# A change to a kernel

A Trainium2 kernel in raw Bass. Each change is traced through the code before it is run; then its result is given, and at the end why.

## The inputs

From the reference program:

~~~python
D_MODEL = 1024
BATCH = 1
SEQ = 128
DEPTH = 2
DEC_BATCH = 1
DEC_SEQ = 256
PAST_LEN = 128
GRID_W = 64
N_AB = (DEPTH + 1) // 2
N_C = DEPTH // 2
EPS = 1e-6
RW_HEADS = 8
RW_HEAD = 64
RW_DIM = RW_HEADS * RW_HEAD
W_LORA = 64
A_LORA = 64
G_LORA = 128
LNX_EPS = 64e-5
RW_IN = 3 * RW_DIM + W_LORA + A_LORA + G_LORA
RW_SPLITS = (RW_DIM, 2 * RW_DIM, 3 * RW_DIM, 3 * RW_DIM + W_LORA, 3 * RW_DIM + W_LORA + A_LORA)
MLA_HEADS = 4
QK_NOPE = 128
QK_ROPE = 64
QK_HEAD = QK_NOPE + QK_ROPE
V_HEAD = 128
Q_LORA = 256
KV_LORA = 128
MLA_DIM = MLA_HEADS * V_HEAD
MLA_IN = Q_LORA + KV_LORA + QK_ROPE
AB_IN = RW_IN + MLA_IN
ROPE_THETA = 10000.0
Q_BLOCK = 128
HY_SHORT = 3
HY_BANDS = 16
HY_EMB = 1 + 2 * HY_BANDS
HY_HIDDEN = 64
HY_TARGET = 1e-2
HY_FAST = 0.3
HY_SLOW = 1.5
PEER_KEYS = 128
PEER_N = PEER_KEYS * PEER_KEYS
PEER_HEADS = 8
PEER_DKEY = 256
PEER_TOPK = 16
TOKEN_BLOCK = 128
kernel_name = 'rwkv7_mla_hyena_peer_prefix_diffusion_step'
~~~

The reference program's inputs, by name, type and shape:

~~~text
x_prompt: float32 [1, 128, 1024]
x_sample: float32 [1, 256, 1024]
state_rwkv_fwd: float32 [1, 1, 8, 64, 64]
state_rwkv_bwd: float32 [1, 1, 8, 64, 64]
cache_mla_ckv: float32 [1, 1, 128, 128]
cache_mla_kpe: float32 [1, 1, 128, 64]
c: float32 [1, 1024]
c_ctx: float32 [1024]
norm_g: float32 [2, 2, 1024]
w_mod: float32 [2, 1024, 6144]
b_mod: float32 [2, 6144]
ab_w_in: float32 [1, 1024, 2240]
rw_mu: float32 [1, 1792]
rw_w0: float32 [1, 2, 512]
rw_w2: float32 [1, 2, 64, 512]
rw_a0: float32 [1, 2, 512]
rw_a2: float32 [1, 2, 64, 512]
rw_g2: float32 [1, 128, 512]
rw_k_k: float32 [1, 512]
rw_k_a: float32 [1, 512]
rw_r_k: float32 [1, 8, 64]
rw_lnx_g: float32 [1, 512]
rw_lnx_b: float32 [1, 512]
mla_q_norm: float32 [1, 256]
mla_q_up: float32 [1, 256, 768]
mla_kv_norm: float32 [1, 128]
mla_kv_up: float32 [1, 128, 1024]
mla_qn: float32 [1, 192]
mla_kn: float32 [1, 192]
ab_w_out: float32 [1, 1024, 1024]
hy_w_in: float32 [1, 1024, 3072]
hy_b_in: float32 [1, 3072]
hy_conv_w: float32 [1, 3, 3072]
hy_conv_b: float32 [1, 3072]
hy_f_w1: float32 [1, 33, 64]
hy_f_b1: float32 [1, 64]
hy_f_w2: float32 [1, 64, 64]
hy_f_b2: float32 [1, 64]
hy_f_w3: float32 [1, 64, 2048]
hy_f_freq: float32 [1, 64]
hy_bias: float32 [1, 1024]
hy_w_out: float32 [1, 1024, 1024]
peer_w_q: float32 [2, 1024, 2048]
peer_keys: float32 [2, 8, 2, 128, 128]
peer_u: float32 [2, 16384, 1024]
peer_v: float32 [2, 16384, 1024]
~~~

## The kernel

This version passes the check below. Parts that the changes do not touch are left out, as marked.

~~~python
from contextlib import ExitStack
from itertools import zip_longest
import numpy as np
import concourse.bass as bass
from concourse import mybir
F32 = mybir.dt.float32
U32 = mybir.dt.uint32
BF16 = mybir.dt.bfloat16
F32R = mybir.dt.float32r
ALU = mybir.AluOpType
ACT = mybir.ActivationFunctionType
AX = mybir.AxisListType
P = 128
D = 1024
KD = D // P
TILES = 3
T = TILES * P
# ... lines 18 to 20 left out
PAIRS = HEADS // 2
CH = 64
NCH = T // CH
MLA_HEADS = 4
QK = 192
KEYTILES = 4
SLOT = 4096
RING = 3
TOPK = 16
SIDES = 16
SLICE = 16
# ... lines 32 to 34 left out
BLOCKS = SLICE // STEPS
BUILD = 8
# ... lines 37 to 43 stand in the diff
JOB = {}
# ... lines 45 to 51 stand in the diff
for _j in range(N_JOBS):
    _uv = [_j - JOB[("uv", _l)] for _l in range(2) if 0 <= _j - JOB[("uv", _l)] < UVJOBS]
    _slot = _uv[0] % UVRING if _uv else _j % RING
    _same = [_i for _i in range(_j) if SLOT_OF[_i] == _slot]
    SLOT_OF.append(_slot)
# ... lines 57 to 66 stand in the diff
          ("norm1b", 6, 1), ("wk1", 28, 1), ("sel1", 1, 3), ("hot1", 6, 1), ("gate1b", (6, 7, 14, 15), 1)]
def plan_banks():
    used, first, groups = [0] * 8, {}, {}
    for stage, gs, n in STAGES:
        first[stage], groups[stage] = list(used), range(gs) if isinstance(gs, int) else gs
        for q in groups[stage]:
            used[q % 8] += n
    return first, groups
FIRST, GROUPS = plan_banks()
def use_of(stage, q, i=0):
    same = [g for g in GROUPS[stage] if g % 8 == q % 8]
    before = FIRST[stage][q % 8] + same.index(q)
# ... lines 79 to 90 left out
for _name, _n in [("mu", 14), ("k_k", 4), ("k_a", 4), ("r_k", 4), ("w0", 8), ("a0", 8), ("g", 32), ("b_mod", 96),
                  ("b_in", 24), ("conv_w", 72), ("conv_b", 24), ("bias", 8), ("f_b1", 1), ("f_b2", 1), ("freq", 1),
                  ("cond", 16)]:
# ... lines 94 to 97 left out
def build(nc, io):
    with ExitStack() as ctx:
        def sb(name, shape, dt=F32):
            return ctx.enter_context(nc.sbuf_tensor(name, shape, dt))
        sems = {}
        def s(name):
            if name not in sems:
                sems[name] = ctx.enter_context(nc.semaphore(name))
            return sems[name]
        ring = sb("ring", [P, RING, SLOT])
        x = sb("x", [P, TILES, D])
        cols = sb("cols", [P, N_COLS])
        modc = sb("modc", [P, 2, 48, 2])
        gsc = sb("gsc", [P, KD, 2])
        condT = sb("condT", [P, KD, 2])
        ident = sb("ident", [P, P])
        stacked = sb("stacked", [P, CH])
        iota = sb("iota", [P, P])
        rep16 = sb("rep16", [P, P * BUILD], BF16)
        ones = sb("ones", [P, P])
        headones = sb("headones", [P, P])
# ... lines 119 to 124 stand in the diff
        s0 = shared[0:64, 3072:4096].rearrange("v (d h k) -> v d h k", d=2, h=HEADS)
        scanmask = shared[:, 4096:4480]
# ... lines 127 to 130 left out
        with nc.sbuf_tensor("arena", [P, 27648], F32) as arena, nc.sbuf_tensor("hT", [P, KD, T], F32) as hT:
            pass
        wd = sb("wd", [P, 2, T, SLICE])
        xs = sb("xs", [P, 2, KD, T], F32R)
        us = sb("us", [P, 2, 2, D], F32R)
        vs = sb("vs", [P, 2, 2, D], F32R)
        gs = sb("gs", [P, 2, 2, T], F32R)
        ohA = sb("ohA", [P, 2, P, BUILD], BF16)
        ohE = sb("ohE", [P, SLICE, BUILD], BF16)
        ohB = sb("ohB", [P, 2, 3, SLICE, BUILD], BF16)
        psum = ctx.enter_context(nc.psum_tensor("psum", [P, 8, 512], F32))
        def area(off, *shape):
            n = 1
            for d in shape:
                n *= d
            assert off + n <= 27648, (off, shape)
            a = arena[:, off:off + n]
            if len(shape) == 1:
                return a
            names = "abcd"[:len(shape)]
            return a.rearrange("p (%s) -> p %s" % (" ".join(names), " ".join(names)),
                               **{names[k]: shape[k] for k in range(len(shape) - 1)})
        rkv = area(0, 12, T)
# ... lines 154 to 162 left out
        q = area(mla0 + 4160, 3, MLA_HEADS, QK)
        kx = area(mla0 + 6464, KEYTILES, MLA_HEADS, QK)
        vx = area(mla0 + 9536, KEYTILES, MLA_HEADS, P)
        qTn = area(mla0 + 11584, MLA_HEADS, T)
        qTr = area(mla0 + 13120, MLA_HEADS, T)
        kTn = area(mla0 + 14656, MLA_HEADS, 4 * P)
        kTr = area(mla0 + 16704, MLA_HEADS, 4 * P)
# ... lines 170 to 172 left out
        rows = area(mla0 + 18752, N_ROWS)
        rope = area(mla0 + 19520, 2, 2, 32)
# ... lines 175 to 181 stand in the diff
        cumx = area(23808, PAIRS, T)
        lr = area(25344, PAIRS, T)
        tr0 = 19200
        flat = ring[:, 0:2, :].rearrange("p s n -> p (s n)")
        assert [SLOT_OF[j] for j in SCRATCH] == [0, 1]
        def transients(base, sa):
            m = [base[:, 2560 + 512 * n:3072 + 512 * n] for n in range(10)]
            return [base[:, 0:2560].rearrange("p (n m c) -> p n m c", n=5, m=PAIRS)] + m + [
                base[:, 7680:7936], base[:, 7936:8192], sa]
# ... lines 191 to 197 stand in the diff
        ysq = area(tr0 + 2048, NCH, PAIRS, CH)
        zexp = area(tr0 + 3584, 2, PAIRS, P)
        vtok = area(tr0 + 4608, NCH, PAIRS, CH)
# ... lines 201 to 231 left out
        oh = area(17152, HEADS, TOPK, TOPK)
# ... lines 233 to 238 stand in the diff
        def landed(eng, job):
            eng.wait_ge(s("landed%d" % SLOT_OF[job]), 16 * LANDING[job])
        def bank_free(eng, stage, g, i=0):
            u = use_of(stage, g, i)
            if not (isinstance(u, int) and u == 0):
                eng.wait_ge(s("bank_free%d" % (g % 8)), u)
            return psum[:, g % 8, :]
        def bank_full(eng, stage, g, i=0):
            eng.wait_ge(s("bank_full%d" % (g % 8)), use_of(stage, g, i) + 1)
            return psum[:, g % 8, :]
        def full(ins, g):
            ins.then_inc(s("bank_full%d" % (g % 8)), 1)
        def copied(eng, stage, g, i=0):
            eng.wait_ge(s("bank_free%d" % (g % 8)), use_of(stage, g, i) + 1)
        def free(ins, g):
            ins.then_inc(s("bank_free%d" % (g % 8)), 1)
# ... lines 255 to 265 left out
        def tell(eng, ins, name, value):
            ins.then_inc(s(name), 1)
            eng.wait_ge(s(name), value)
# ... lines 269 to 303 left out
        def _(sp):
            for ap, src in [(x[:, 0, :], io["x_prompt"][0]),
# ... lines 306 to 309 left out
                sp.dma_start(ap, src).then_inc(s("inputs"), 16)
            def job_load(j, k, used):
                if used is not None:
                    sp.wait_ge(s("slot_used"), used)
# ... lines 314 to 325 left out
            for l in range(2):
                first = JOB[("uv", l)]
# ... lines 328 to 333 left out
        def _(pool):
            bank_full(pool, "norm0", 5)
            for ap, src in [(masks, io["masks"]), (rows, io["rows"].to_broadcast([P, N_ROWS])),
# ... lines 337 to 341 left out
                pool.dma_start(ap, src).then_inc(s("mixer_params"), 16)
# ... lines 343 to 361 left out
            pool.wait_ge(s("scan_done"), 1)
# ... lines 363 to 371 left out
        def _(pe):
# ... lines 373 to 381 stand in the diff
                    for k in range(KD):
                        ins = mm(b[0:2, :], condT[:, k, :], w[:, k, :], start=k == 0, stop=k == KD - 1)
                        if k == 0 and job > 0:
                            hand_back(ins)
                    full(ins, n)
                def columns(n):
# ... lines 388 to 395 stand in the diff
                    if n > 0:
                        columns(n - 1)
                columns(3)
            def norm_transposes(stage):
                for t in range(TILES):
                    pe.wait_ge(s("normed"), NORM_NO[stage] * TILES + t + 1)
                    for h in range(2):
                        b = bank_free(pe, stage, 2 * t + h)
                        for k in range(4):
                            ins = nc.tensor.transpose(b[:, k * P:(k + 1) * P],
                                                      (xn, xn2)[t % 2][:, (4 * h + k) * P:(4 * h + k + 1) * P], ident[:])
                            if stage != "norm1" and t == 0 and h == 0 and k == 0:
                                hand_back(ins)
                        full(ins, 2 * t + h)
# ... lines 410 to 423 left out
            def out_product(l):
                for j in range(2):
                    job = JOB[("out", l)] + j
                    landed(pe, job)
                    w = slot(job).rearrange("p (k n) -> p k n", k=KD)
                    for t in range(TILES):
                        token_product("out%d" % l, 3 * j + t, w, 512, t, back=j == 1 and t == 0)
            def gate_rows(stage, l):
                pe.wait_ge(s("gate_cols"), GATE_NO[stage] + 1)
                for c in range(2):
                    for h in range(2):
                        g = GROUPS[stage][2 * c + h]
                        b = bank_free(pe, stage, g)
                        for k in range(4):
                            ins = mm(b[:, k * P:(k + 1) * P], gate_bc[:, 8 * c + 4 * h + k, :], ident[:],
                                     start=True, stop=True)
                            if (c, h, k) == (0, 0, 0) and (stage[-1] == "b" or stage == "gate1"):
                                hand_back(ins)
# ... lines 442 to 449 stand in the diff
            for j in range(4):
                job = JOB[("in", 0)] + j
                landed(pe, job)
                w = slot(job).rearrange("p (k n) -> p k n", k=KD)
                for m in range(4 if j < 3 else 2):
                    feature_product("in0", 4 * j + m, w, slice(m * P, (m + 1) * P), back=j > 0 and m == 0)
            job = JOB[("in", 0)] + 4
            landed(pe, job)
            for t in range(TILES):
                token_product("in0", 14 + t, slot(job).rearrange("p (k n) -> p k n", k=KD), 448, t, back=t == 0)
            small = slot(JOB[("small", 0)])
            q_up = small[:, 0:1536].rearrange("p (k n) -> p k n", k=2)
            kv_up = small[:, 1536:2560]
            w2a2 = small[:, 2560:3584].rearrange("p (d n) -> p d n", d=2)
            g2 = small[:, 3584:4096]
# ... lines 465 to 502 left out
            for h in range(MLA_HEADS):
# ... lines 504 to 506 left out
                for t in range(TILES):
                    keys = slice(0, P) if t == 0 else slice(P, 4 * P)
# ... lines 509 to 535 left out
            for d in range(2):
                for part in range(2):
                    for m in range(PAIRS):
                        g = 8 * d + 4 * part + m
                        b = bank_free(pe, "lora", g)
                        full(mm(b[:, 0:T], w2a2[:, d, m * P:(m + 1) * P], lora_rhs[:, part, :],
                                start=True, stop=True), g)
            for m in range(PAIRS):
                b = bank_free(pe, "lora", 16 + m)
                full(mm(b[:, 0:T], g2[:, m * P:(m + 1) * P], gd, start=True, stop=True), 16 + m)
            pe.wait_ge(s("mixer_params"), 16 * 8)
            for d in range(2):
                for h in range(2):
                    b = bank_free(pe, "state_in", 2 * d + h)
                    for n in range(2):
                        m = 2 * h + n
# ... lines 552 to 567 stand in the diff
                S = ST[:, 0 if stage == "scanp" else 1, d]
                def pairs(g, lhsT, rhs, n=P):
                    b = bank_free(pe, stage, sg(d, g), i)
                    for m in range(PAIRS):
                        ins = mm(b[:, m * n:(m + 1) * n], lhsT(m), rhs(m), start=True, stop=True)
                    full(ins, sg(d, g))
# ... lines 574 to 627 left out
                for m in range(PAIRS):
# ... lines 629 to 631 left out
                    ins = mm(o, RbT[:, m * P:(m + 1) * P], SA[:, m * CH:(m + 1) * CH], start=False, stop=True)
                full(ins, sg(d, 24))
                b = bank_free(pe, stage, sg(d, 25), i)
                for m in range(PAIRS):
                    o = b[:, m * CH:(m + 1) * CH]
                    mm(o, ktok[:, m * P:(m + 1) * P], Vt[:, m * CH:(m + 1) * CH], start=True, stop=False)
                    ins = mm(o, btok[:, m * P:(m + 1) * P], SA[:, m * CH:(m + 1) * CH], start=False, stop=True)
                full(ins, sg(d, 25))
# ... lines 640 to 643 left out
            for d in range(2):
                pe.wait_ge(s("state_ready%d" % d), 3)
                b = bank_free(pe, "state_out", d)
                for m in range(PAIRS):
                    ins = nc.tensor.transpose(b[0:64, m * P:(m + 1) * P], ST[:, 0, d, m, :], ident[:])
# ... lines 649 to 660 stand in the diff
            gate_rows("gate0", 0)
            for g in range(NCH, 2 * NCH):
                copied(pe, "yT", g)
            copied(pe, "att", 5, MLA_HEADS - 1)
            out_product(0)
            def peer(l):
# ... lines 667 to 670 left out
                for j in range(4):
                    job = JOB[("wq", l)] + j
                    landed(pe, job)
                    w = slot(job).rearrange("p (k n) -> p k n", k=KD)
                    for m in range(4):
                        feature_product("wk%d" % l, WQ[4 * j + m], w, slice(m * P, (m + 1) * P), back=m == 0)
                        if m == 0 and j > 0:
                            key_products(l, j - 1)
# ... lines 679 to 685 stand in the diff
                        ins = nc.tensor.transpose(b[:, n * P:(n + 1) * P], pick[:, n, :], ident[:])
                        if n == 0 and t == (TILES - 1, 0)[l]:
                            hand_back(ins)
                    full(ins, SELG[l])
# ... lines 690 to 694 left out
            def key_products(l, g):
                copied(pe, "wk%d" % l, WQ[4 * g + 2])
                copied(pe, "wk%d" % l, WQ[4 * g + 3])
                for t in range(TILES):
                    b = bank_free(pe, "wk%d" % l, KEYG[t][g])
                    for k in range(4):
                        side = 4 * g + k
                        ins = mm(b[:, k * P:(k + 1) * P], qT[:, side, t * P:(t + 1) * P], subkeys[:, side, :],
                                 start=True, stop=True)
                    full(ins, KEYG[t][g])
            def hot(l):
# ... lines 706 to 715 left out
                def products(out, a, b, start, stop, used=False):
                    for n, (ka, kb) in enumerate(((0, 0), (0, 1), (1, 0))):
                        ins = mm(out, a[ka], b[kb], start=start and n == 0, stop=stop and n == 2,
                                 skip_group_check=True)
                        if used and n == 0:
                            ins.then_inc(s("slot_used"), 1)
# ... lines 722 to 781 left out
            for j in range(6):
                job = JOB[("in", 1)] + j
# ... lines 784 to 860 left out
        def _(dve):
# ... lines 862 to 865 left out
            def rms(ss, n, count, eps=EPS):
                a = stat[:, ss:ss + n]
                V.tensor_scalar(a, a, 1.0 / count, eps, ALU.mult, ALU.add).then_inc(s("to_root"), 1)
# ... lines 869 to 891 left out
            def add_out(stage, gate, order):
                for n in (1, 3):
                    copied(dve, gate, GROUPS[gate][n])
                for g, t, h in order:
# ... lines 896 to 902 left out
                    ins = V.tensor_tensor(xs, xs, tmp, ALU.add)
                    if g == 5:
                        x_new[0] += 1
                        tell(dve, ins, "x_new", x_new[0])
# ... lines 907 to 909 left out
            L(V.memset(ones[:], 1.0))
            dve.wait_ge(s("cond_sig"), 1)
            cond = cols[:, COLS["cond"]:COLS["cond"] + 16].rearrange("p (k c) -> p k c", k=KD)
# ... lines 913 to 919 stand in the diff
            mu = cols[:, COLS["mu"]:COLS["mu"] + 14]
            L(V.tensor_scalar(stat[:, 32:46], mu, 0.5, None, ALU.mult))
            L(V.tensor_scalar(stat[:, 46:60], mu, -1.0, 1.0, ALU.mult, ALU.add))
            for g in range(14):
                dst = rkv[:, g, :] if g < 12 else (wdad, gd)[g - 12]
                pd = pad[:, g % 2, :]
                dve.wait_ge(s("bank_free%d" % (g % 8)), use_of("in0", g) + 1)
                L(V.tensor_tensor(padt[:, 1:386], pd[:, 0:385], pd[:, 2:387], ALU.add))
                L(V.tensor_scalar(padt[:, 1:386], padt[:, 1:386], stat[:, 32 + g:33 + g], None, ALU.mult))
                om = stat[:, 46 + g:47 + g]
                L(V.scalar_tensor_tensor(dst[:, 0:P], pd[:, 1:129], om, padt[:, 1:129], ALU.mult, ALU.add))
                tell(dve, V.scalar_tensor_tensor(dst[:, P:T], pd[:, 130:386], om, padt[:, 130:386], ALU.mult, ALU.add),
# ... lines 932 to 1012 left out
            for d in range(2):
                for m in range(PAIRS):
                    copied(dve, "lora", 8 * d + m)
                    copied(dve, "lora", 8 * d + 4 + m)
                L(V.tensor_scalar(ld, ld, decay, None, ALU.mult))
                for m in range(PAIRS):
                    L(V.tensor_tensor_scan(cum[:, m, :], scanmask, ld[:, m, :], 0.0, ALU.mult, ALU.add))
                tell(dve, V.tensor_tensor(cumx, cum, ld, ALU.subtract), "cums", d + 1)
                dve.wait_ge(s("decays"), d + 1)
                tr, ta, tb, tk = (tilde[:, 4 * d + n] for n in range(4))
                L(V.tensor_tensor(tr, tr, rkv[:, 0:4, :], ALU.mult))
# ... lines 1024 to 1027 left out
                for m in range(PAIRS):
                    L(V.tensor_scalar(lr[:, m, :], lr[:, m, :], -1.0, col("k_a", m), ALU.add, ALU.mult))
                kd = cum
# ... lines 1031 to 1046 stand in the diff
                b = bank_full(dve, "state_in", g)
                free(V.tensor_copy(ST[:, 1, d, 2 * h:2 * h + 2, :], b[:, 0:2 * CH].rearrange("p (m c) -> p m c", m=2)), g)
                copied(dve, "state_in", g)
# ... lines 1050 to 1064 stand in the diff
                c = chunk
                def expand(n):
                    src = tilde[:, 4 * d + n]
                    L(V.tensor_copy(ex[0:64, n, :, 0:CH], src[0:64, :, bass.ts(c, CH)]))
                    V.tensor_copy(ex[64:P, n, :, CH:P], src[64:P, :, bass.ts(c, CH)]).then_inc(s("expanded%d" % d), 1)
# ... lines 1070 to 1079 left out
                eye = head_bc(ident[:], P, PAIRS)
# ... lines 1081 to 1086 left out
                V.tensor_tensor(blocks(TT), blocks(TT), eye, ALU.add).then_inc(s("t_ready%d" % d), 1)
# ... lines 1088 to 1092 left out
                for lev in range(1, 6):
# ... lines 1094 to 1103 left out
                    V.tensor_copy(stat[:, 62:63], ones[:, 0:1]).then_inc(s("t_ready%d" % d), 1)
# ... lines 1105 to 1112 left out
                ins = V.tensor_tensor(Sf, Sf, b[:, 0:256], ALU.add)
# ... lines 1114 to 1117 left out
                else:
                    ins = V.tensor_copy(stat[:, 61:62], ones[:, 0:1])
# ... lines 1120 to 1125 left out
            with dve.Fori(0, 4) as i:
                back = dve.snap(5 - i)
                enter(i * per + (c0 + 2 * per))
# ... lines 1129 to 1134 stand in the diff
            n = NCH * PAIRS
            mean, var = stat[:, 0:n], stat[:, n:2 * n]
            L(V.tensor_reduce(mean, yr, AX.X, ALU.add))
# ... lines 1138 to 1140 left out
            L(V.tensor_reduce(var, ysr, AX.X, ALU.add))
            rms(n, n, CH, LNX_EPS)
            L(V.tensor_tensor(ycr, ycr, bc(var, CH), ALU.mult))
# ... lines 1144 to 1156 stand in the diff
                free(V.tensor_tensor(vtok[:, c], b[:, 0:256].rearrange("p (m v) -> p m v", m=PAIRS), cf, ALU.mult), c)
# ... lines 1158 to 1169 stand in the diff
                norm("norm%db" % l, l, 1)
                for g, t in [(g, t) for g in range(4) for t in range(TILES)]:
# ... lines 1172 to 1239 left out
                def dense(g, tok, par):
                    dve.wait_ge(s("w_ready"), g + 1)
                    V.tensor_reduce(wd[:, par, bass.ds(tok, BUILD), :], psum[:, 7, 0:3 * SLICE * BUILD].rearrange(
                        "p (t m n) -> p t n m", t=BUILD, m=3), AX.X, ALU.add).then_inc(s("w_copied"), 1)
                def step(lin, sl, j, u, par, where):
# ... lines 1245 to 1248 left out
                    if build:
                        first = sl(SLICE * BUILD, SLICE * BUILD)
# ... lines 1251 to 1310 left out
            V.tensor_copy(stat[:, 62:63], ones[:, 0:1]).then_inc(s("slot_used"), 1)
            dve.wait_ge(s("slot_used"), JOB[("in", 1)] + 6)
# ... lines 1313 to 1377 left out
            V.tensor_copy(stat[:, 62:63], ones[:, 0:1]).then_inc(s("y_done"), 1)
        @block.scalar
        def _(act):
# ... lines 1381 to 1387 left out
            def norm(stage, l, part):
# ... lines 1389 to 1395 left out
                tell(act, ins, "x_squares", no + 1)
                root(0, 3)
                act.wait_ge(s("gsc_ready"), no + 1)
                for t in range(TILES):
                    c = 0 if t == 0 else 1
                    for h in range(2):
                        b = bank_full(act, stage, 2 * t + h)
                        for j in range(4):
                            k = 4 * h + j
# ... lines 1405 to 1420 stand in the diff
                    row(n)
                    if n > 0:
                        columns(n - 1)
                columns(3)
            def gate_rows(stage):
                for c in range(2):
                    for h in range(2):
                        g = GROUPS[stage][2 * c + h]
                        b = bank_full(act, stage, g)
                        free(A(gate_row[:, c, 512 * h:512 * h + 512], b, ACT.Copy), g)
# ... lines 1431 to 1440 stand in the diff
                if g >= 2:
                    act.wait_ge(s("shifted"), g - 1)
                b = bank_full(act, "in0", g)
                L(A(pad[:, g % 2, 1:129], b[:, 0:P], ACT.Copy))
                free(A(pad[:, g % 2, 130:386], b[:, P:T], ACT.Copy), g)
            for t in range(TILES):
                b = bank_full(act, "in0", 14 + t)
                free(A(mla[:, t, :], b[:, 0:448], ACT.Copy), 14 + t)
# ... lines 1449 to 1476 left out
            for h in range(MLA_HEADS):
                if h > 0:
                    bank_full(act, "att", 4, h - 1)
                for t, (o, n) in enumerate(((0, 1), (1, 3), (4, 3))):
# ... lines 1481 to 1487 left out
                    A(stat[:, 60:61], ones[:, 0:1], ACT.Copy).then_inc(s("exps"), 1)
# ... lines 1489 to 1495 left out
            A(lora_rhs[64:P, 1, :], wdad[64:P, :], ACT.Copy).then_inc(s("lora_in"), 1)
# ... lines 1497 to 1500 left out
            for d in range(2):
                if d == 0:
                    act.wait_ge(s("kk_ready"), 1)
                else:
                    act.wait_ge(s("dir_done"), 1)
                for part, (dst, name) in enumerate(((ld, "w0"), (lr, "a0"))):
                    for m in range(PAIRS):
                        g = 8 * d + 4 * part + m
                        b = bank_full(act, "lora", g)
# ... lines 1510 to 1515 left out
                for n, (dst, src, sign) in enumerate((((tr, cum, 1.0), (ta, cumx, 1.0), (tb, cum, -1.0)),
                                                      ((tr, cumx, -1.0), (ta, cum, -1.0), (tb, cumx, 1.0)))[d]):
                    ins = A(dst, src, ACT.Exp, scale=sign)
# ... lines 1519 to 1528 stand in the diff
                    L(A(ex[0:64, n, :, 0:CH], src[0:64, :, bass.ts(chunk, CH)], ACT.Copy))
                    A(ex[64:P, n, :, CH:P], src[64:P, :, bass.ts(chunk, CH)], ACT.Copy).then_inc(s("expanded%d" % d), 1)
                yield
                for g, dst in ((1, NT), (5, ktok), (6, btok), (7, Vt)):
                    b = bank_full(act, stage, sg(d, g), i)
                    free(A(dst, b[:, 0:dst.shape[1]], ACT.Copy), sg(d, g))
                g = 8
                for lev in range(1, 6):
                    yield
                    b = bank_full(act, stage, sg(d, g), i)
                    free(A(Pm, b, ACT.Copy), sg(d, g))
                    g += 3
                for g, dst in ((22, Xt), (23, SA)):
                    yield
                    b = bank_full(act, stage, sg(d, g), i)
                    free(A(dst, b[:, 0:256], ACT.Copy), sg(d, g))
# ... lines 1545 to 1551 left out
            for d in range(2):
                b = bank_full(act, "state_out", d)
                free(A(s0[:, d].rearrange("v h k -> v (h k)"), b[0:64, :], ACT.Copy), d)
                copied(act, "state_out", d)
                A(stat[:, 60:61], ones[:, 0:1], ACT.Copy).then_inc(s("state_copied"), 1)
                act.wait_ge(s("state_copied"), d + 1)
            with act.Fori(0, 4) as i:
                back = act.snap(5 - i)
# ... lines 1560 to 1566 stand in the diff
                landed(act, JOB[("keys", l)])
                A(subkeys.rearrange("p a n -> p (a n)"), slot(JOB[("keys", l)])[:, 0:2048],
                  ACT.Copy).then_inc(s("subkeys_in"), 1)
                def scores(g):
                    for t in range(TILES):
                        b = bank_full(act, "wk%d" % l, KEYG[t][g])
                        free(A(sc[:, 4 * g:4 * g + 4, t, :], blocks(b), ACT.Copy), KEYG[t][g])
                for g in range(16):
                    b = bank_full(act, "wk%d" % l, WQ[g])
                    free(A(qT[:, g, :], b[:, 0:T], ACT.Copy), WQ[g])
                    if g > 0 and g % 4 == 0:
                        scores(g // 4 - 1)
# ... lines 1579 to 1585 stand in the diff
                    free(A(sel[:, 0:3, t * P:(t + 1) * P], b[:, 0:384].rearrange("p (n c) -> p n c", n=3), ACT.Copy),
                         SELG[l])
                j0 = JOB[("uv", l)]
                c0 = P * l
                A(xs[:, 0], hT[:], ACT.Copy).then_inc(s("x_hi"), 1)
                def u_part(u):
                    A(us[:, u % 2, 0, :], table(j0, u)[0], ACT.Copy).then_inc(s("u_hi"), 1)
                def step(lin, sl, j, u, par, where):
                    n = lin(STEPS, c0 + u)
                    if where != "end":
                        if u % 2 == 1:
                            job = j0 + (u + 1) // 2
                            act.wait_ge(s("landed%d" % SLOT_OF[job]), lin(16, 16 * LANDING[job]))
# ... lines 1599 to 1601 left out
                    A(vs[:, u % 2, 0, :], table(j0, u)[1], ACT.Copy).then_inc(s("v_hi"), 1)
                    act.wait_ge(s("h_ready"), n + 1)
                    at_least(act, "g_made", n - 1)
                    A(gel[:, u % 2, :], psum[:, 6, 0:T], ACT.Gelu_apprx_tanh).then_inc(s("gelu_done"), 1)
                    act.wait_ge(s("g_made"), n + 1)
                    A(gs[:, u % 2, 0, :], gw[:, u % 2, :], ACT.Copy).then_inc(s("g_hi"), 1)
                landed(act, j0)
                u_part(0)
                def first_dense(g, tok, par):
                    act.wait_ge(s("w_ready"), g + 1)
                    A(wd[:, 0, bass.ds(tok, BUILD), :], psum[:, 6 + par, 0:SLICE * BUILD].rearrange(
                        "p (t n) -> p t n", t=BUILD), ACT.Copy).then_inc(s("w_copied"), 1)
# ... lines 1614 to 1649 left out
def weight_jobs(w):
    n = -(-w.shape[1] // 512)
    out = np.zeros((n, P, KD, 512), np.float32)
    for j in range(n):
        part = w[:, 512 * j:512 * (j + 1)]
        out[j, :, :, :part.shape[1]] = part.reshape(KD, P, -1).transpose(1, 0, 2)
    return out.reshape(n, P, SLOT)
# ... lines 1657 to 1686 left out
    for L, o in ((P, 0), (2 * P, P)):
# ... lines 1688 to 1694 left out
def scan_masks():
    j, t = np.arange(P)[:, None] % CH, np.arange(P)[None, :] % CH
    out = []
    for d in range(2):
        for lev in range(6):
# ... lines 1700 to 1703 left out
            out.append(m)
    out += [j < t, j <= t, j > t, j >= t]
    return np.stack(out, 1).astype(np.float32)
def fill(n):
    return np.zeros((P, n), np.float32)
def kernel(**inputs):
# ... lines 1710 to 1712 left out
    f = np.float32
    zpos, window = hyena_constants()
# ... lines 1715 to 1721 stand in the diff
            small[:, 0:1536] = a["mla_q_up"][0].reshape(2, P, 768).transpose(1, 0, 2).reshape(P, 1536)
            small[:, 1536:2560] = a["mla_kv_up"][0]
# ... lines 1724 to 1730 stand in the diff
            win[:, 0:3072] = window.reshape(P, 3072)
            flt[0:64, 0:2048] = a["hy_f_w3"][0]
# ... lines 1733 to 1741 left out
            jobs += [win[None], flt[None], dft[None], weight_jobs(a["hy_w_out"][0])]
        keys = fill(SLOT)
        keys[:, 0:2048] = a["peer_keys"][l].reshape(SIDES, P, P).transpose(2, 0, 1).reshape(P, 2048)
        jobs += [keys[None], weight_jobs(a["peer_w_q"][l])]
# ... lines 1746 to 1800 left out
~~~

## The check

Each version is built for the chip and then run in the instruction-level simulator with its race detector on. The run must end, and the outputs must be finite and agree with the reference within bounds. A version can fail by a data race, a semaphore race, a deadlock, NaN or inf, wrong values, a read of memory that it has not written, or a refusal by the build. The simulator fills memory that was never written with NaN and refuses most reads of bytes that still belong to an earlier tile.

## Change 1, to the kernel above

~~~diff
--- before.py
+++ after.py
@@ -37,7 +37,8 @@
 PER_STEP = T // BUILD // SLICE
 NG = T // BUILD
 UVJOBS = 64
-JOB_COUNTS = [[("mod", 12), ("in", 5), ("small", 1), ("scratch", 2), ("out", 2), ("keys", 1), ("wq", 4), ("mod1", 12),
+JOB_COUNTS = [[("mod", 4), ("in", 5), ("small", 1), ("mod0b", 8), ("scratch", 2), ("out", 2), ("keys", 1), ("wq", 4),
+               ("mod1", 12),
                ("uv", UVJOBS)],
               [("in", 6), ("window", 1), ("filter", 1), ("dft", 1), ("out", 2), ("keys", 1),
                ("wq", 4), ("uv", UVJOBS)]]
@@ -45,7 +46,7 @@
 N_JOBS = 0
 for _l, _jobs in enumerate(JOB_COUNTS):
     for _name, _n in _jobs:
-        JOB[("mod", 1) if _name == "mod1" else (_name, _l)] = N_JOBS
+        JOB[{"mod": "mod0", "mod1": "sel0"}.get(_name, _name), _l] = N_JOBS
         N_JOBS += _n
 SLOT_OF, BEFORE, LANDING = [], [], []
 SCRATCH = [JOB[("scratch", 0)], JOB[("scratch", 0)] + 1]
@@ -57,10 +58,10 @@
     BEFORE.append(_same[-1] if _same else -1)
     LANDING.append(len([_i for _i in _same if _i not in SCRATCH]) + 1)
 SCAN_GROUPS = tuple(sorted(8 * (_g // 4) + 4 * _d + _g % 4 for _d in range(2) for _g in range(26)))
-STAGES = [("mod0", 8, 3), ("norm0", 6, 1), ("in0", 17, 1), ("qkvT", 3, 1), ("up", 14, 1), ("headT", 16, 1),
-          ("att", 6, MLA_HEADS), ("knorm", 4, 1), ("lora", 20, 1), ("state_in", 4, 1), ("coef", 1, 1),
+STAGES = [("mod0", 8, 1), ("norm0", 6, 1), ("in0", 17, 1), ("qkvT", 3, 1), ("up", 14, 1), ("headT", 16, 1),
+          ("att", 6, MLA_HEADS), ("knorm", 4, 1), ("lora", 20, 1), ("state_in", 4, 1), ("mod0b", 8, 2),
           ("scanp", SCAN_GROUPS, 2), ("state_out", 2, 1), ("scans", SCAN_GROUPS, 4),
-          ("yT", 12, 1), ("gate0", 4, 1), ("out0", 6, 1), ("norm0b", 6, 1), ("wk0", 28, 1),
+          ("coef", (6,), 1), ("yT", 12, 1), ("gate0", 4, 1), ("out0", 6, 1), ("norm0b", 6, 1), ("wk0", 28, 1),
           ("sel0", 9, 3), ("hot0", 6, 1), ("gate0b", (6, 7, 14, 15), 1),
           ("norm1", 6, 1), ("in1", 24, 1), ("hid", 2, 1), ("filt", 12, 1), ("norm_f", 4, 1),
           ("filtF", 12, 1), ("zT", 6, 1), ("zF", 12, 1), ("conv", 8, 1), ("gate1", 4, 1), ("out1", 6, 1),
@@ -119,6 +120,7 @@
         stat = sb("stat", [P, 64])
         elast = sb("elast", [P, 2, PAIRS, NCH])
         coef = sb("coef", [P, PAIRS, NCH])
+        row2 = sb("row2", [P, 512])
         shared = sb("shared", [P, 4480])
         masks = shared[:, 0:2048].rearrange("p (m c) -> p m c", m=16)
         ST = shared[:, 2048:3072].rearrange("p (s d m v) -> p s d m v", s=2, d=2, m=PAIRS)
@@ -175,7 +177,7 @@
         rtmp = area(mla0 + 19648, 4, 2, MLA_HEADS, 32)
         assert mla0 + 19648 + 1024 <= 27648
         tilde = area(5376, 8, PAIRS, T)
-        gateT = area(17664, PAIRS, T)
+        ksum = area(17664, PAIRS, T)
         kk = area(19200, PAIRS, T)
         ld = area(20736, PAIRS, T)
         cum = area(22272, PAIRS, T)
@@ -191,7 +193,7 @@
         scan_mem = [transients(arena[:, tr0:tr0 + 8192], area(tr0 + 8192, 256)), transients(flat, area(4608, 256))]
         y = area(1536, NCH, PAIRS, CH)
         lora_rhs = area(26880, 2, T)
-        bexp = area(26880, 2, P)
+        bexp = row2[:, 0:256].rearrange("p (b n) -> p b n", b=2)
         bonus_w = area(0, PAIRS, T)
         lnx = area(tr0, 2, PAIRS, CH)
         yc = area(tr0 + 512, NCH, PAIRS, CH)
@@ -233,6 +235,8 @@
         pick = area(19200, 3, P)
         subkeys = area(20480, SIDES, P)
         modrow = area(22528, 2, 512)
+        MODROW = {"mod0": (modrow[:, 0], modrow[:, 1]), "sel0": (modrow[:, 0], modrow[:, 1]),
+                  "mod0b": (area(26880, 512), row2[:])}
         block = ctx.enter_context(nc.Block())
         def slot(job):
             return ring[:, SLOT_OF[job], :]
@@ -373,9 +377,9 @@
             mm = nc.tensor.matmul
             def hand_back(ins, jobs=1):
                 ins.then_inc(s("slot_used"), jobs)
-            def adaln_jobs(l, stage, i):
+            def adaln_jobs(stage, i):
                 def row(n):
-                    job = JOB[("mod", l)] + 4 * i + n
+                    job = JOB[(stage, 0)] + 4 * i + n
                     w = slot(job).rearrange("p (k n) -> p k n", k=KD)
                     landed(pe, job)
                     b = bank_free(pe, stage, n, i)
@@ -388,8 +392,10 @@
                     copied(pe, stage, n, i)
                     b = bank_free(pe, stage, 4 + n, i)
                     for m in range(4):
-                        ins = nc.tensor.transpose(b[:, 2 * m:2 * m + 2], modrow[0:2, n % 2, m * P:(m + 1) * P],
-                                                  ident[0:2, 0:2])
+                        ins = nc.tensor.transpose(b[:, 2 * m:2 * m + 2],
+                                                  MODROW[stage][n % 2][0:2, m * P:(m + 1) * P], ident[0:2, 0:2])
+                        if (stage, i, n, m) == ("mod0b", 1, 3, 0):
+                            hand_back(ins)
                     full(ins, 4 + n)
                 for n in range(4):
                     row(n)
@@ -442,8 +448,7 @@
                         full(ins, g)
             pe.wait_ge(s("inputs"), 16 * 8)
             pe.wait_ge(s("cond_ready"), 1)
-            for i in range(3):
-                adaln_jobs(0, "mod0", i)
+            adaln_jobs("mod0", 0)
             norm_transposes("norm0")
             copied(pe, "norm0", 4)
             copied(pe, "norm0", 5)
@@ -552,16 +557,9 @@
                         ins = nc.tensor.transpose(b[:, n * 64:(n + 1) * 64],
                                                   s0[:, d, 2 * m:2 * m + 2, :].rearrange("v h k -> v (h k)"),
                                                   ident[0:64, 0:64])
-                        if (d, h, n) == (0, 0, 0):
-                            hand_back(ins)
                     full(ins, 2 * d + h)
-            b = bank_free(pe, "coef", 0)
-            for n in range(PAIRS * NCH):
-                pe.wait_ge(s("bonus_exp"), n + 1)
-                ins = mm(b[:, n:n + 1], bexp[:, n % 2, :], ones[:, 0:1], start=True, stop=True)
-                if n < PAIRS * NCH - 1:
-                    ins.then_inc(s("bonus_mm"), 1)
-            full(ins, 0)
+            for i in range(2):
+                adaln_jobs("mod0b", i)
             def scan_item(stage, i, d, base):
                 ex, NT, NTm, Tm, TT, Pm, KT, RkT, RbT, ktok, btok, Vt, Xt, SA = scan_mem[d]
                 r_, a_, b_, k_, v_ = (ex[:, n] for n in range(5))
@@ -649,12 +647,19 @@
                 full(ins, d)
             with pe.Fori(0, 4) as i:
                 both(scan_item("scans", i, d, 2) for d in range(2))
+            b = bank_free(pe, "coef", 6)
+            for n in range(PAIRS * NCH):
+                pe.wait_ge(s("bonus_exp"), n + 1)
+                ins = mm(b[:, n:n + 1], bexp[:, n % 2, :], ones[:, 0:1], start=True, stop=True)
+                if n < PAIRS * NCH - 1:
+                    ins.then_inc(s("bonus_mm"), 1)
+            full(ins, 6)
             for part, name in enumerate(("vexp_ready", "yexp_ready")):
                 for c in range(NCH):
                     pe.wait_ge(s(name), c + 1)
                     b = bank_free(pe, "yT", NCH * part + c)
                     for m in range(PAIRS):
-                        ins = mm(b[:, m * CH:(m + 1) * CH], zexp[:, part, m, :], stacked[:], start=True, stop=True)
+                        ins = mm(b[:, m * CH:(m + 1) * CH], zexp[:, c % 2, m, :], stacked[:], start=True, stop=True)
                         if (part, c, m) == (0, 0, 0):
                             hand_back(ins, len(SCRATCH))
                     full(ins, NCH * part + c)
@@ -679,7 +684,7 @@
                 key_products(l, 3)
                 for t in range(TILES):
                     if l == 0:
-                        adaln_jobs(1, "sel0", t)
+                        adaln_jobs("sel0", t)
                     pe.wait_ge(s("picked%d" % l), t + 1)
                     b = bank_free(pe, "sel%d" % l, SELG[l], t)
                     for n in range(3):
@@ -913,7 +918,7 @@
             tell(dve, V.tensor_tensor(condT[:], condT[:], cond, ALU.mult), "cond_ready", 1)
             L(V.tensor_copy(rep16.rearrange("p (n t) -> p n t", t=BUILD), bc(iota[:], BUILD)))
             for n in range(4, 8):
-                copied(dve, "mod0", n, 2)
+                copied(dve, "mod0", n)
             norm("norm0", 0, 0)
             bank_full(dve, "norm0", 5)
             tell(dve, V.memset(pad, 0.0), "pad_zero", 1)
@@ -1031,16 +1036,15 @@
                 L(V.scalar_tensor_tensor(kd, lr, 1.0, rkv[:, 4:8, :], ALU.add, ALU.mult))
                 L(V.tensor_tensor(tk, tk, kd, ALU.mult))
                 if d == 0:
-                    tell(dve, V.tensor_copy(gateT, kd), "dir_done", 1)
+                    tell(dve, V.tensor_copy(ksum, kd), "dir_done", 1)
                 else:
-                    L(V.tensor_tensor(gateT, gateT, kd, ALU.add))
-            L(V.tensor_tensor(bonus_w, gateT, rkv[:, 0:4, :], ALU.mult))
-            L(V.memset(bexp, 0.0))
+                    L(V.tensor_tensor(ksum, ksum, kd, ALU.add))
+            L(V.tensor_tensor(bonus_w, ksum, rkv[:, 0:4, :], ALU.mult))
             for m in range(PAIRS):
                 ins = V.tensor_scalar(bonus_w[:, m, :], bonus_w[:, m, :], col("r_k", m), None, ALU.mult)
                 if m < PAIRS - 1:
                     L(ins)
-            tell(dve, ins, "gate_free", 1)
+            L(ins)
             L(V.memset(ST[:, 0], 0.0))
             for g in range(4):
                 d, h = g // 2, g % 2
@@ -1050,15 +1054,6 @@
             L(V.memset(y, 0.0))
             for d in range(2):
                 tell(dve, V.memset(scan_mem[d][0], 0.0), "state_ready%d" % d, 1)
-            for n in range(PAIRS * NCH):
-                m, c = n // NCH, n % NCH
-                if n >= 2:
-                    dve.wait_ge(s("bonus_mm"), n - 1)
-                L(V.tensor_copy(bexp[0:64, n % 2, 0:CH], bonus_w[0:64, m, c * CH:(c + 1) * CH]))
-                tell(dve, V.tensor_copy(bexp[64:P, n % 2, CH:P], bonus_w[64:P, m, c * CH:(c + 1) * CH]), "bonus_exp", n + 1)
-            b = bank_full(dve, "coef", 0)
-            free(V.tensor_copy(coef[:].rearrange("p m c -> p (m c)"), b[:, 0:PAIRS * NCH]), 0)
-            copied(dve, "coef", 0)
             def scan_item(stage, i, d, base, chunk, seq):
                 ex, NT, NTm, Tm, TT, Pm, KT, RkT, RbT, ktok, btok, Vt, Xt, SA = scan_mem[d]
                 S = ST[:, seq, d]
@@ -1129,6 +1124,7 @@
                 both(scan_item("scans", i, d, 2, (i + 2, back)[d], 1) for d in range(2))
             enter(c0 + 6 * per)
             bank_full(dve, "scans", sg(1, 25), 3)
+            L(V.memset(bexp, 0.0))
             tell(dve, V.memset(zexp, 0.0), "scan_done", 1)
             yr = y.rearrange("p c m v -> p (c m) v")
             ycr, ysr = (a.rearrange("p c m v -> p (c m) v") for a in (yc, ysq))
@@ -1144,13 +1140,9 @@
             dve.wait_ge(s("lnx_loaded"), 16 * 4)
             for m, op in ((0, ALU.mult), (1, ALU.add)):
                 L(V.tensor_tensor(yc, yc, lnx[:, m].unsqueeze(1).to_broadcast([P, NCH, PAIRS, CH]), op))
-            def expand_z(part, src, c, name):
-                if c > 0:
-                    bank_full(dve, "yT", NCH * part + c - 1)
-                L(V.tensor_copy(zexp[0:64, part, :, 0:CH], src(0)))
-                tell(dve, V.tensor_copy(zexp[64:P, part, :, CH:P], src(1)), name, c + 1)
-            for c in range(NCH):
-                expand_z(0, lambda h, c=c: rkv[64 * h:64 * h + 64, 8:12, c * CH:(c + 1) * CH], c, "vexp_ready")
+            bank_full(dve, "coef", 6)
+            free(V.tensor_copy(coef[:].rearrange("p m c -> p (m c)"), psum[:, 6, 0:PAIRS * NCH]), 6)
+            copied(dve, "coef", 6)
             for c in range(NCH):
                 b = bank_full(dve, "yT", c)
                 cf = coef[:, :, c:c + 1].to_broadcast([P, PAIRS, CH])
@@ -1158,12 +1150,21 @@
                 copied(dve, "yT", c)
                 L(V.tensor_tensor(yc[:, c], yc[:, c], vtok[:, c], ALU.add))
             copied(dve, "lora", 19)
+            def expand_y(c):
+                if c > 1:
+                    bank_full(dve, "yT", NCH + c - 2)
+                L(V.tensor_copy(zexp[0:64, c % 2, :, 0:CH], yc[0:64, c]))
+                tell(dve, V.tensor_copy(zexp[64:P, c % 2, :, CH:P], yc[64:P, c]), "yexp_ready", c + 1)
+            expand_y(0)
             for c in range(NCH):
-                expand_z(1, lambda h, c=c: yc[64 * h:64 * h + 64, c], c, "yexp_ready")
+                if c < NCH - 1:
+                    expand_y(c + 1)
                 g = NCH + c
                 b = bank_full(dve, "yT", g)
                 free(V.tensor_tensor(hT[:, 0:4, c * CH:(c + 1) * CH], b[:, 0:256].rearrange("p (m v) -> p m v", m=PAIRS),
-                                     gateT[:, :, c * CH:(c + 1) * CH], ALU.mult), g)
+                                     hT[:, 0:4, c * CH:(c + 1) * CH], ALU.mult), g)
+            for n in range(4, 8):
+                copied(dve, "mod0b", n, 1)
             gate_columns("gate0", 0, 2)
             add_out("out0", "gate0", [(3 * j + t, t, j) for j in range(2) for t in range(TILES)])
             def peer(l):
@@ -1405,16 +1406,16 @@
                             ins = A(hT[:, k, t * P:(t + 1) * P], b[:, j * P:(j + 1) * P], ACT.Identity,
                                     bias=modc[:, l, 24 * part + k, c:c + 1], scale=gsc[:, k, c:c + 1])
                         free(ins, 2 * t + h)
-            def adaln_jobs(l, stage, i):
+            def adaln_jobs(l, stage, i, first):
                 def row(n):
                     if n > 1:
                         bank_full(act, stage, 2 + n, i)
                     b = bank_full(act, stage, n, i)
-                    free(A(modrow[0:2, n % 2, :], b[0:2, :], ACT.Copy), n)
+                    free(A(MODROW[stage][n % 2][0:2, :], b[0:2, :], ACT.Copy), n)
                 def columns(n):
                     b = bank_full(act, stage, 4 + n, i)
                     for m in range(4):
-                        j = 16 * i + 4 * n + m
+                        j = 4 * (first + n) + m
                         ins = A(modc[:, l, j, :], b[:, 2 * m:2 * m + 2], ACT.Identity, bias=col("b_mod", 48 * l + j))
                     free(ins, 4 + n)
                 for n in range(4):
@@ -1431,10 +1432,7 @@
             act.wait_ge(s("inputs"), 16 * 8)
             cond = cols[:, COLS["cond"]:COLS["cond"] + 16].rearrange("p (k c) -> p k c", k=KD)
             A(condT[:], cond, ACT.Sigmoid).then_inc(s("cond_sig"), 1)
-            for i in range(3):
-                if i > 0:
-                    bank_full(act, "mod0", 7, i - 1)
-                adaln_jobs(0, "mod0", i)
+            adaln_jobs(0, "mod0", 0, 0)
             norm("norm0", 0, 0)
             act.wait_ge(s("pad_zero"), 1)
             for g in range(14):
@@ -1519,10 +1517,13 @@
                     if n < 2:
                         L(ins)
                 tell(act, ins, "decays", d + 1)
-            act.wait_ge(s("gate_free"), 1)
             for m in range(PAIRS):
                 b = bank_full(act, "lora", 16 + m)
-                free(A(gateT[:, m, :], b[:, 0:T], ACT.Copy), 16 + m)
+                free(A(hT[:, m, :], b[:, 0:T], ACT.Copy), 16 + m)
+            for i in range(2):
+                if i > 0:
+                    bank_full(act, "mod0b", 7, i - 1)
+                adaln_jobs(0, "mod0b", i, 4 + 4 * i)
             def scan_item(stage, i, d, base, chunk):
                 ex, NT, NTm, Tm, TT, Pm, KT, RkT, RbT, ktok, btok, Vt, Xt, SA = scan_mem[d]
                 for n, src in ((3, tilde[:, 4 * d + 3]), (4, rkv[:, 8:12, :])):
@@ -1560,7 +1561,23 @@
                 enter(i * per + (c0 + 2 * per))
                 both(scan_item("scans", i, d, 2, (i + 2, back)[d]) for d in range(2))
             enter(c0 + 6 * per)
+            act.wait_ge(s("scan_done"), 1)
+            for n in range(PAIRS * NCH):
+                m, c = n // NCH, n % NCH
+                if n >= 2:
+                    act.wait_ge(s("bonus_mm"), n - 1)
+                L(A(bexp[0:64, n % 2, 0:CH], bonus_w[0:64, m, c * CH:(c + 1) * CH], ACT.Copy))
+                A(bexp[64:P, n % 2, CH:P], bonus_w[64:P, m, c * CH:(c + 1) * CH], ACT.Copy).then_inc(s("bonus_exp"), 1)
             root(24, 24)
+            for c in range(NCH):
+                if c > 1:
+                    bank_full(act, "yT", c - 2)
+                for h in range(2):
+                    ins = A(zexp[64 * h:64 * h + 64, c % 2, :, CH * h:CH * h + CH],
+                            rkv[64 * h:64 * h + 64, 8:12, c * CH:(c + 1) * CH], ACT.Copy)
+                    if h == 0:
+                        L(ins)
+                ins.then_inc(s("vexp_ready"), 1)
             gate_rows("gate0")
             def peer(l):
                 norm("norm%db" % l, l, 1)
@@ -1579,7 +1596,7 @@
                 scores(3)
                 for t in range(TILES):
                     if l == 0:
-                        adaln_jobs(1, "sel0", t)
+                        adaln_jobs(1, "sel0", t, 4 * t)
                     act.wait_ge(s("shifted_tops"), 3 * l + t + 1)
                     A(pick[:, 2, :], pick[:, 2, :], ACT.Exp).then_inc(s("tops_exp"), 1)
                     b = bank_full(act, "sel%d" % l, SELG[l], t)
@@ -1715,7 +1732,8 @@
     jobs = []
     for l in range(2):
         if l == 0:
-            jobs.append(weight_jobs(a["w_mod"][0]))
+            mod = weight_jobs(a["w_mod"][0])
+            jobs.append(mod[0:4])
             w = a["ab_w_in"][0]
             jobs += [weight_jobs(w[:, :1792]), weight_jobs(w[:, 1792:])]
             small = fill(SLOT)
@@ -1724,7 +1742,7 @@
             small[0:64, 2560:3584] = a["rw_w2"][0].transpose(1, 0, 2).reshape(64, 1024)
             small[64:P, 2560:3584] = a["rw_a2"][0].transpose(1, 0, 2).reshape(64, 1024)
             small[:, 3584:4096] = a["rw_g2"][0]
-            jobs += [small[None], np.zeros((2, P, SLOT), np.float32), weight_jobs(a["ab_w_out"][0])]
+            jobs += [small[None], mod[4:12], np.zeros((2, P, SLOT), np.float32), weight_jobs(a["ab_w_out"][0])]
         else:
             jobs.append(weight_jobs(a["hy_w_in"][0]))
             win, flt, dft = fill(SLOT), fill(SLOT), fill(SLOT)
~~~

### Trace

1. Inventory, in diff order.
 - JOB_COUNTS: mod becomes 4, and mod0b (8 jobs) goes after small. The JOB names are remapped.
 - STAGES: mod0 has one round; mod0b (8 groups, 2 rounds) follows state_in; coef moves to bank 6 after scans.
 - New `row2` [P,512]. `gateT` becomes `ksum`, `bexp` moves into row2, and `MODROW` is new.
 - PE: `adaln_jobs` takes a stage, with a hand_back at ("mod0b",1,3,0). The small hand_back at state_in is removed. mod0b runs before the scans, and the coef products run after them. zexp is indexed by c % 2.
 - DVE: waits on mod0 round 0 only. bonus_w is kept, `gate_free` and the bonus loop are dropped, and bexp is zeroed after the scans. coef is read late, expand_y is pipelined, and the gate comes from hT.
 - ACT: one mod0 round, lora 16..19 into hT, then mod0b. After scan_done come the bexp and zexp fills.
 - Host: job arrays are reordered to match.

2. Job numbers: mod0 0-3, in 4-8, small 9, mod0b 10-17, scratch 18-19, out 20-21, keys 22, wq 23-26, sel0 27-38. Is the host list the same? It gives mod[0:4], 4+1 in jobs, small, mod[4:12], two zero jobs, out. It agrees, and sel0 still starts at 27.

3. Slots are `_j % RING`: small 9 is in slot 0 (it was job 17 in slot 2), and jobs 10..17 are in slots 1,2,0,1,2,0,1,2. Scratch 18 and 19 are in 0 and 1, so the assert holds. Slot 0 therefore holds jobs 9, 12, 15 and slot 1 holds 10, 13, 16 before scratch.

4. Is a hand_back lost? Job 3 is returned by the first norm0 transpose. Job 9 is returned by `if k == 0 and job > 0` in the row of job 10, jobs 10..16 by the rows of 11..17, and job 17 by the new transpose increment. Each job has one return. The Trainium skill's TensorE page says matmuls start and complete in program order, so the first matmul of the next row vouches for the previous row. The count closes.

5. Who frees slots 0 and 1 for scan direction 1? `scan_mem[1]` is `transients(flat, ...)`, with flat = `ring[:, 0:2, :]`. Its ex is flat columns 0..2559, wholly inside slot 0. The first writer is DVE: `tell(dve, V.memset(scan_mem[d][0], 0.0), "state_ready%d" % d, 1)`. The DVE lines before it are all printed: memset ST, four rounds of `bank_full(dve, "state_in", g)` / copy / `copied`, then memset y. No wait on slot_used, a landed semaphore or a mod0b bank stands between.

6. Was that enough before? The old slot 0 and 1 jobs (15, 16) were in0 jobs, whose products lie behind lora and state_in, and small was in slot 2. A full state_in bank implied both slots were quiet. The deleted coef code stood after these memsets and did not guard them.

7. Now run it. PE issues the state_in transposes, then mod0b i=0.
 - Row 0 (job 10, slot 1) waits for landed1 and for bank 0, freed by the DVE copy of state_in 0. Its first matmul returns job 9.
 - That return lets SP load job 12 into slot 0. PE row 2 reads all eight k blocks of slot 0.
 - In round i=1, row 1 reads job 15 in slot 0. Row 2 reads job 16 in slot 1.
 - Beside this, DVE needs only the state_in banks 0..3 before it writes zeros over slot 0.
 
 Does ACT order the two? ACT frees lora 16..19, then mod0b banks, and never waits on state_ready. Does PE? Its mod0b rows wait only on landed and bank_free; the state_ready waits belong to later work. The memset and job 12's DMA write, and the PE reads of jobs 12 and 15, have no path either way.

8. Could later sync repair it? DVE's `copied(dve, "mod0b", n, 1)` comes after the scans, in front of gate_columns. SP's load body is partly left out. Even if it delayed the loads until after the memset, jobs 12 and 15 would fill ex with weights after the zeroing, leaving the off-diagonal halves nonzero, since expand writes only the diagonal blocks. DVE's own expand, `V.tensor_copy(ex[0:64, n, ...])`, has no printed mod0b wait either. The fault stands.

9. PSUM: state_in frees banks 0..3 by DVE, and mod0b rows use 0..3 and columns 4..7, twice. In round 1 ACT waits `bank_full(act, "mod0b", 7, i - 1)` before overwriting its row. coef on bank 6 is written after all scans in PE order, and group 6 is consistent in every call. No cycle shows there.

10. MODROW: `area(26880, 512)` aliases lora_rhs and direction 0's first two 256-wide transients. ACT writes it after `bank_full(act, "lora", 19)`, so PE's lora reads are done. ACT's own scan writes come after the last mod0b column bank is full. This aliasing is ordered.

11. Gate in hT: ACT writes hT[:, 0:4], whose in0 reads finished before lora. DVE multiplies in place after `copied(dve, "lora", 19)`. Legal and ordered. bonus_w (0..1535) does not meet y (1536..3071), nor v at 3072..4607.

12. bexp and zexp: both memsets precede scan_done, for which ACT waits. The third bexp fill waits bonus_mm >= 1, when product 0 has completed; n=23 waits for 22. zexp c=2 waits for yT 0. expand_y(0) follows DVE's reads of all six part-0 banks, so both halves are free. Closed.

13. Space: ring 49152, x 12288, arena with hT 122880, shared 17920, cols by the printed counts 1268, small tiles 5792, sum 209300. With row2's 2048 it is 211348, against about 208 KiB = 212992. The later overlay (wd through ohB) is 118528, below 122880. It fits on printed lines with about 1,500 bytes over; lines 127-130 are left out.

14. Weighing: the certain fault is steps 5-8. Slot 0 is zeroed by DVE for the direction-1 scan while mod0b jobs 12 and 15 are still to be loaded there and read by PE. Wrong values would follow, but the unordered accesses are met first by the race detector. A space refusal is a small residual. The forecast is a data race on ring slot 0.

Verdict before the run: it fails with a data race (chance of passing: 6 in 100).

### Result

The version failed with a data race.

~~~text
RaceCondition: Single-core race (core 0)
WRITE(ring) without proper synchronization with prior op WRITE(ring) that updates landed0 to 80, but this WRITE only waited on landed0 >= 64. The prior op is SDMA packets on HWDGE queue of SP (qSPDynamicHW) engines 0,1,2,3,4,5,6,7,8,9,10,11,12,13,14,15 (#20 on engine 0).
Prior Instruction I-77 :  SP DMACopy out=[dt.float32@ring_set:[[12288, 128], [1, 4096]], R64[SP_bcreg0_lo:SP_bcreg0_hi]] in=[dt.float32@in_stream_set:R[SP_tmp_75][[4096, 128], [1, 4096]], R64[SP_bcreg0_lo:SP_bcreg0_hi]] queue=qSPDynamicHW mode=Copy oob_is_err=True cce_op=AluOpType.bypass single_packet=False ant_dge_precooked=True  update:S[landed0]+=16
Current Instruction I-7839 : DVE Memset wait:S[state_ready0]>=1 out=[dt.float32@ring_set:[[12288, 128], [1, 2560]]] mode=Const constant=0  update:S[state_ready1]++1
~~~

## Trying a fix

Steps 3 and 5 to 8 found this. `landed0` reaches 80 with job 12, the fifth load of slot 0; the `DVE Memset` of columns 0..2559 waited only for 64, the load of small (job 9). Direction 1 must wait until job 12 and also jobs 13, 15 and 16 are used.

~~~diff
--- before.py
+++ after.py
@@ -1053,4 +1053,6 @@
                 copied(dve, "state_in", g)
             L(V.memset(y, 0.0))
+            for n in range(4, 8):
+                copied(dve, "mod0b", n, 1)
             for d in range(2):
                 tell(dve, V.memset(scan_mem[d][0], 0.0), "state_ready%d" % d, 1)
@@ -1164,6 +1166,4 @@
                 free(V.tensor_tensor(hT[:, 0:4, c * CH:(c + 1) * CH], b[:, 0:256].rearrange("p (m v) -> p m v", m=PAIRS),
                                      hT[:, 0:4, c * CH:(c + 1) * CH], ALU.mult), g)
-            for n in range(4, 8):
-                copied(dve, "mod0b", n, 1)
             gate_columns("gate0", 0, 2)
             add_out("out0", "gate0", [(3 * j + t, t, j) for j in range(2) for t in range(TILES)])
~~~

Bank 7 is freed in round 1 after ACT reads PE's last column transposes, which follow the products of jobs 10..17 and their landed waits. The DVE state_in copies precede the new wait, so PE can reach it without a cycle. The moved wait still covers `gate_columns`. Scan releases by ACT follow the counted ones, and those by DVE follow the wait. No space is added. The main risk is a second fault hidden behind left-out scan lines. Chance of passing: 83 in 100.

The patched version passed the check.

The pass bears out the cause in the simulator; the patched version was not run on a chip. The patch cures the race by holding the memset until all mod0b products and columns are finished. It orders more than needed: direction 0's memset, which lies in the arena, waits too, and both memsets wait also for job 17 in slot 2 and for ACT's last copies. Job 10, which also lies in slot 1, is covered by the same wait. The queued mod0b jobs stay, and the later wait was only moved up.

## Why change 1 failed

The deciding rule comes from the Trainium skill's DMA page: a DMA's data is known to have landed only once the full increment of its completion semaphore has arrived. Before the change the last loads of slots 0 and 1 were in0 jobs, covered by the state_in chain that step 6 names. A chip could be harmed: the memset can zero modulation weights before PE reads them, or a load can leave weights in `ex`. Not run on a chip.

The trace in hindsight. The forecast was right. Steps 5 and 7 decided it, and both hold for the memset of `scan_mem[1][0]`.

The recount agrees on jobs 10 to 17, slots 0 and 1, the 1268 bytes of cols, 211348 bytes and the about 1,500 left over.

Step 4's "Each job has one return" rested on left-out lines for job 8. Steps 7 and 8 claimed missing waits partly over left-out SP and scan code; the message confirms that for the memset. Step 7's "never waits on state_ready" rests on left-out ACT lines: ACT's `scan_item` writes `ex`, which DVE zeroes first, so some wait that is not printed must order ACT behind that memset. That change 1 was built and ran settles the space doubt of step 13; the patched version's pass settles, in the simulator, the return count of step 4 and the closures of steps 9 to 12.

To carry over. When new jobs are queued into a ring whose slots later serve as scratch, recount the last job in each scratch slot. Then check that the first scratch write on every engine is ordered, by its own wait or through another engine, after that job has landed and been read.
